# A change to a kernel

A Trainium2 kernel in raw Bass. Each change is traced through the code before it is run; then its result is given, and at the end why.

## The inputs

From the reference program:

~~~python
D_MODEL = 1024
BATCH = 1
SEQ = 256
DEPTH = 1
DEC_BATCH = 8
DEC_SEQ = 4
PAST_LEN = 256
PAGE_SIZE = 128
HEAD_DIM = 64
H_A = 8
HKV_A = 1
G_A = H_A // HKV_A
H_IDX = 8
D_IDX = 64
TOPK_A_MAX = 256
H_B = 8
HKV_B = 2
G_B = H_B // HKV_B
MOBA_BLOCK = 256
TOPK_B = 3
D_FF = 2752
ROPE_THETA = 10000.0
EPS = 1e-6
Q_BLOCK = 128
W_QA = H_A * HEAD_DIM
W_KA = HKV_A * HEAD_DIM
W_VA = HKV_A * HEAD_DIM
W_QI = H_IDX * D_IDX
W_KI = D_IDX
W_WI = H_IDX
W_QB = H_B * HEAD_DIM
W_KB = HKV_B * HEAD_DIM
W_VB = HKV_B * HEAD_DIM
N_IN = W_QA + W_KA + W_VA + W_QI + W_KI + W_WI + W_QB + W_KB + W_VB + 2 * D_MODEL
kernel_name = "hybrid_dsa_moba_macaron_step"
_drawn_inputs = setup_inputs
def setup_inputs(seed: int = 0) -> dict:
    key = jax.random.key(seed)
    ks = jax.random.split(key, 32)
    n_pages = PAST_LEN // PAGE_SIZE
    n_used = DEC_BATCH * n_pages
    n_pool = n_used + n_used // 4
    def nrm(k, shape, scale=1.0):
        return jax.random.normal(k, shape, jnp.float32) * scale
    def gain(k, shape):
        return 1.0 + 0.01 * jax.random.normal(k, shape, jnp.float32)
    page_table = jax.random.permutation(ks[7], n_pool)[:n_used].reshape(DEC_BATCH, n_pages).astype(jnp.int32)
    return {
        "x_prompt": nrm(ks[0], (BATCH, SEQ, D_MODEL)),
        "x_sample": nrm(ks[1], (DEC_BATCH, DEC_SEQ, D_MODEL)),
        "cache_k_a": nrm(ks[2], (DEPTH, n_pool, PAGE_SIZE, HKV_A, HEAD_DIM)),
        "cache_v_a": nrm(ks[3], (DEPTH, n_pool, PAGE_SIZE, HKV_A, HEAD_DIM)),
        "cache_kidx_a": nrm(ks[4], (DEPTH, n_pool, PAGE_SIZE, D_IDX)),
        "cache_k_b": nrm(ks[5], (DEPTH, n_pool, PAGE_SIZE, HKV_B, HEAD_DIM)),
        "cache_v_b": nrm(ks[6], (DEPTH, n_pool, PAGE_SIZE, HKV_B, HEAD_DIM)),
        "page_table": page_table,
        "ffn1_norm": gain(ks[8], (DEPTH, D_MODEL)),
        "ffn1_w_in": nrm(ks[9], (DEPTH, D_MODEL, 2 * D_FF), D_MODEL ** -0.5),
        "ffn1_w_out": nrm(ks[10], (DEPTH, D_FF, D_MODEL), D_FF ** -0.5),
        "mix_norm": gain(ks[11], (DEPTH, D_MODEL)),
        "w_in": nrm(ks[12], (DEPTH, D_MODEL, N_IN), D_MODEL ** -0.5),
        "q_norm_a": gain(ks[13], (DEPTH, HEAD_DIM)),
        "k_norm_a": gain(ks[14], (DEPTH, HEAD_DIM)),
        "q_norm_b": gain(ks[15], (DEPTH, HEAD_DIM)),
        "k_norm_b": gain(ks[16], (DEPTH, HEAD_DIM)),
        "gate_bias": nrm(ks[17], (DEPTH, 2 * D_MODEL), 0.01),
        "w_up_a": nrm(ks[18], (DEPTH, H_A * HEAD_DIM, D_MODEL), (H_A * HEAD_DIM) ** -0.5),
        "w_up_b": nrm(ks[19], (DEPTH, H_B * HEAD_DIM, D_MODEL), (H_B * HEAD_DIM) ** -0.5),
        "w_out": nrm(ks[20], (DEPTH, D_MODEL, D_MODEL), D_MODEL ** -0.5),
        "ffn2_norm": gain(ks[21], (DEPTH, D_MODEL)),
        "ffn2_w_in": nrm(ks[22], (DEPTH, D_MODEL, 2 * D_FF), D_MODEL ** -0.5),
        "ffn2_w_out": nrm(ks[23], (DEPTH, D_FF, D_MODEL), D_FF ** -0.5),
    }
def setup_inputs(seed=0):
    import zlib
    import numpy as np
    out = dict(_drawn_inputs(seed))
    spreads = {}
    factors = {'ffn1_norm': 7.722,
     'mix_norm': 4.898,
     'q_norm_a': 52.953,
     'k_norm_a': 32.371,
     'q_norm_b': 56.998,
     'k_norm_b': 22.032,
     'gate_bias': 64.0,
     'ffn2_norm': 42.088}
    for name, (base, spread) in spreads.items():
        noise = np.random.default_rng([zlib.crc32(name.encode()), seed]).standard_normal(out[name].shape)
        drawn = base * np.exp(spread * noise) if base else spread * noise
        out[name] = __import__('jax').numpy.asarray(drawn.astype(out[name].dtype))
    for name, factor in factors.items():
        out[name] = (out[name] * factor).astype(out[name].dtype)
    return out
~~~

## The kernel

This version passes the check below. Parts that the changes do not touch are left out, as marked.

~~~python
from contextlib import ExitStack
import numpy as np
import concourse.bass as bass
from concourse import mybir
F32 = mybir.dt.float32
F32R = mybir.dt.float32r
BF16 = mybir.dt.bfloat16
I32 = mybir.dt.int32
ALU = mybir.AluOpType
ACT = mybir.ActivationFunctionType
AX = mybir.AxisListType.X
P = 128
EPS = 1e-6
ROPE_THETA = 10000.0
NEG = -float(2.0 ** 100)
TAKEN = -3.0e38
TAKEN_LIMIT = -2.0e38
NP_TOK, N_SEQ, N_NEW = 256, 8, 4
NS_TOK = N_SEQ * N_NEW
N = NP_TOK + NS_TOK
PAST = 256
PAGE = 128
NPG = PAST // PAGE
HD = 64
HEADS = 8
TOPK_PROMPT = NP_TOK // 4
TOPK_SAMPLE = (PAST + N_NEW) // 4
NK_S = PAST + NS_TOK
D = 1024
KB = D // P
DFF = 2752
FB = -(-DFF // P)
FTAIL = DFF - (FB - 1) * P
TC = 256
NR, NU = 3, 4
AHEAD = NU
C_ID, C_SWAP, C_BLK, C_ONE = 0, P, 2 * P, 3 * P
C_COS, C_SIN = 4 * P, 4 * P + N
C_CAUSAL = C_SIN + N
C_MASKS = C_CAUSAL + 2 * P
C_EXP = C_MASKS + NK_S
C_EXPT = C_EXP + 2 * P
C_HSEL = C_EXPT + 2 * NS_TOK
C_ALL = C_HSEL + HEADS
def shape_constants():
# ... lines 46 to 48 left out
    pos = np.concatenate([np.arange(NP_TOK), np.tile(PAST + np.arange(N_NEW), N_SEQ)]).astype(np.float32)
    ang = (pos[None, :] * inv[:, None]).astype(np.float32)
    c[:, C_COS:C_COS + N] = np.tile(np.cos(ang), (4, 1))
    c[:, C_SIN:C_SIN + N] = np.tile(np.concatenate([-np.sin(ang), np.sin(ang)]), (2, 1))
# ... lines 53 to 69 left out
def weight_plan():
    tiles, units, first = [], [], {}
    def ffn(f):
        first[f"G{f}"] = len(tiles), len(units)
        w = f"ffn{f}_w_in"
        for t in range(FB // 2):
            width = min(TC, DFF - TC * t)
            n = len(tiles)
            for c0 in (0, DFF):
                tiles.append([(0, P, 0, KB, 0, width, w, 0, c0 + TC * t)])
            for m in range(2):
                for g in range(2):
                    units.append((n + g, m * P, min(P, width - m * P), KB))
        first[f"D{f}"] = len(tiles), len(units)
        w = f"ffn{f}_w_out"
        for c in range(D // TC):
            for k0 in range(0, FB, KB):
                kb = min(KB, FB - k0)
                n = len(tiles)
                full = kb - (k0 + kb == FB)
                tiles.append([(0, P, 0, full, 0, TC, w, k0 * P, c * TC)])
                if full < kb:
                    tiles[-1].append((0, FTAIL, full, 1, 0, TC, w, (FB - 1) * P, c * TC))
                units.extend((n, m * P, P, kb) for m in range(2))
    def one(*cols):
        tiles.append([(0, P, 0, KB, a, w, "w_in", 0, s) for a, w, s in cols])
    ffn(1)
    first["P"] = len(tiles), len(units)
# ... lines 98 to 111 left out
    at = lambda m, a: [(a + qbh[2 * m + s][0], HD, qbh[2 * m + s][2]) for s in range(2)]
# ... lines 113 to 136 left out
U_QI, U_KA, U_KI, U_KB, U_VB, U_VW, U_QB, U_QA, U_GATE, U_END = 0, 4, 5, 6, 7, 8, 9, 13, 17, 33
NORMED = [U_KA, U_KB] + list(range(U_QB, U_QA + 4))
LAST_QUERY = {U_KB: 0, U_QB + 3: 1, U_QA + 3: 2}
ROTATED = [u for u in range(U_GATE) if u not in (U_VB, U_VW)]
GAIN_OF = {U_KA: 41, U_KB: 43} | {u: 42 for u in range(U_QB, U_QB + 4)} | {u: 40 for u in range(U_QA, U_QA + 4)}
GAIN_ROWS = 44
IDX, MOBA, DSA = 0, 1, 2
N_STEPS = 24
STEPS_OF_SLOT = {12 + i: [2 * i, 2 * i + 1] for i in range(4)} | {u: [u - 9] for u in range(17, U_END)}
KEY_SLOTS = {u: (2 * u - 2, 2 * u - 1) for u in range(1, 7)}
TOK_SLOT = 11
ROT_DELAY = 3
CHORE_SLOT, CHORES_PER_SLOT = 18, 3
def step_kind(m):
    kind, a = divmod(m, 8)
    return (kind, 1, a) if a < 4 else (kind, 0, a - 4) if a < 6 else (kind, 2, a - 6)
def step_heads(form, i):
    return (i // 2, [2 * (i % 2), 2 * (i % 2) + 1], 2 * P) if form == 1 else (i, [0, 1, 2, 3], P)
def out_group(m):
    kind, form, i = step_kind(m)
    g = (kind - 1) * 3 + {1: 0, 0: 1, 2: 2}[form]
    return g, i == {1: 3, 0: 1, 2: 1}[form]
def build(nc, a, o):
    tiles, units, first = weight_plan()
# ... lines 161 to 168 left out
    with ctx:
        sems = {}
        def sem(name):
            sems[name] = ctx.enter_context(nc.semaphore(name))
            return sems[name]
        here = [-(-nc.sbuf_base // 128) * 128]
        def sb(name, shape, dt=F32, at=None):
            size = int(np.prod(shape[1:])) * (2 if dt == BF16 else 4)
            where = here[0] if at is None else at
            t = nc.alloc_sbuf_tensor_at(name, shape, dt, offset=where)
            if at is None:
                here[0] += -(-size // 32) * 32
            return t, where
        def new(name, shape, dt=F32):
            return sb(name, shape, dt)[0]
        raw = new("raw", [P, NR, KB, TC])
        whi = new("whi", [P, NU, KB, P], F32R)
        wlo = new("wlo", [P, NU, KB, P], F32R)
# ... lines 187 to 189 left out
        hhi, at_h = sb("hhi", [P, FB, N], F32R)
        hlo = new("hlo", [P, FB, N], F32R)
        blk = lambda i: at_h + i * N * 4
        xtok, _ = sb("xtok", [P, 3, D], at=at_h)
        qi, _ = sb("qi", [P, 4, N], at=blk(0))
        qb, _ = sb("qb", [P, 4, N], at=blk(4))
        qa, _ = sb("qa", [P, 4, N], at=blk(8))
        bhi, _ = sb("bhi", [P, 4, N], F32R, at=blk(0))
        blo, _ = sb("blo", [P, 4, N], F32R, at=blk(12))
        ahi, _ = sb("ahi", [P, 4, N], F32R, at=blk(4))
        alo, _ = sb("alo", [P, 4, N], F32R, at=blk(16))
        gates, _ = sb("gates", [P, 16, N], at=blk(20))
        kv, _ = sb("kv", [P, 5, N], at=blk(36))
        roots, _ = sb("roots", [P, 2, N], at=blk(41))
        masksb, _ = sb("masksb", [NS_TOK, NK_S], BF16, at=blk(43))
        expb, _ = sb("expb", [NS_TOK, 2 * P], BF16, at=blk(43) + 2 * NK_S)
        kt, at_kt = sb("kt", [P, 3, N_SEQ, PAST])
        ytok, _ = sb("ytok", [P, 3, D], at=at_kt)
        mhi, _ = sb("mhi", [P, KB, N], F32R, at=blk(36))
        mlo, _ = sb("mlo", [P, KB, N], F32R, at=at_kt)
# ... lines 210 to 216 left out
        tmp = new("tmp", [P, 2, 1, N])
        act_tmp = new("act_tmp", [P, 2, 1, N])
        rms, ssq = act_tmp[:, 0, 0, :], act_tmp[:, 1, 0, :]
        rstd = new("rstd", [P, N])
        sq_block = (act_tmp[:, 0, 0, :], rstd[:, :])
        eps_col = new("eps_col", [P, 16])
# ... lines 223 to 225 left out
        rows, _ = sb("rows", [GAIN_ROWS, P], at=at_att)
# ... lines 227 to 247 left out
        ps = [ctx.enter_context(nc.psum_tensor(f"ps{i}", [P, 512], F32)) for i in range(8)]
        zloc = ([qi[:, i, :] for i in range(4)] + [kv[:, i, :] for i in range(5)]
                + [qb[:, i, :] for i in range(4)] + [qa[:, i, :] for i in range(4)])
        KT_OF = {IDX: 0, MOBA: 1, DSA: 2}
        Q_OF = {IDX: qi, MOBA: qb, DSA: qa}
        K_OF = {IDX: kv[:, 1, :], MOBA: kv[:, 2, :], DSA: kv[:, 0, :]}
        c_ = lambda at, n, rows_=P: cst[0:rows_, at:at + n]
        raw_in = [sem(f"raw_in{i}") for i in range(NR)]
        up_b_done, a_gated, b_gated, x_rest_in = [sem(s) for s in "up_b_done a_gated b_gated x_rest_in".split()]
        (const_in, consts_in, x_in, rows_in, ptab_in, pages_in, out_done, gains_T, gains_ready, scaled_gains, masks_ready,
         xT_done, x_ready, squares_ready, ms_done, root_ready, rstd_ready, scaled, n_hi, n_lo,
         w_hi, w_lo, unit_done, gate_scaled, up_scaled, silu_done, pair_free, prod_ready, h_hi, h_lo, down_evac, keysT_done, keysT_act, keysT_dve,
# ... lines 260 to 270 left out
        LOOP_TILES, LOOP_UNITS, LOOP_PAIRS = 6, 12, 6
        G_LOOPS = FB // 2 // 3
        G_HEAD = 2
        D_LOOPS = D // TC // 2
        FIRST_SPLITS = {4: (0,), 7: (1,), 8: (2, 3)}
        MS_AFTER = (2, 1)
        MS_BANK = (7, 0, 7)
        BANKS_FREE = 3
        DOWN_FREE = 3
        UP_A_BANK = (0, 1, 4, 5)
        UP_B_BANK = (7, 6, 2, 3)
        KEYS_BANK = (3, 0)
        def landed_per_turn(n):
            return landed[n + LOOP_TILES] - landed[n]
        def keys_of(g):
            return kt[:, g // 4, :, :].rearrange("p b k -> p (b k)")[:, (g % 4) * 512:(g % 4 + 1) * 512]
        def index_among(u, those):
            return those.index(u)
        def sample_columns(ap, kind, s):
            order = "p (b s m t) -> p s m b t" if kind == MOBA else "p (b m s t) -> p s m b t"
            return ap.rearrange(order, b=N_SEQ, m=4, s=2, t=N_NEW)[:, s]
        def z_bank(u):
            return (6, 7, 1, 2)[u] if u < 4 else 6 + u % 2
        def last_of_bank(u):
            return u - 2 if u >= 6 else u - 4
        def out_views(t, bank, kind, form):
            if form < 2:
                return [(t[:, :, form * P:(form + 1) * P], bank[:, :].rearrange("p (m q) -> p m q", m=4))]
            halves = [slice(s * HD, (s + 1) * HD) for s in range(2)]
            return [(t[h, :, NP_TOK:N].rearrange("p m (b t) -> p m b t", t=N_NEW),
                     sample_columns(bank[h, 0:2 * P], kind, s)) for s, h in enumerate(halves)]
        block = ctx.enter_context(nc.Block())
        @block.sync
        def _(sp):
            def load(n, it=None, turns=1):
                if n >= NR:
                    free = max(tile_split[n - NR + LOOP_TILES * i] - LOOP_UNITS * i for i in range(turns))
                    free = free if it is None else free + LOOP_UNITS * it
                    sp.wait_ge(w_hi, free)
                    sp.wait_ge(w_lo, free)
                for p0, np_, k0, nk, c0, w, name, r0, s0 in tiles[n]:
                    src = a[name][r0:r0 + nk * np_, :]
                    if it is None:
                        src = src[:, s0:s0 + w]
                    else:
                        step = tiles[n + LOOP_TILES][0][8] - tiles[n][0][8]
                        src = src[:, bass.ds(it * step + s0, w)]
                    sp.dma_start(raw[p0:p0 + np_, n % NR, k0:k0 + nk, c0:c0 + w],
                                 src.rearrange("(k p) c -> p k c", p=np_)).then_inc(raw_in[n % NR], 16)
            sp.dma_start(xtok[0:NS_TOK, 2, :], a["x_sample"].rearrange("b t d -> (b t) d")).then_inc(x_in, 16)
            for cols, x_part_in in ((slice(0, D // 2), x_in), (slice(D // 2, D), x_rest_in)):
                sp.dma_start(xtok[:, 0:2, cols], a["x_prompt"].rearrange("b (t p) d -> p (b t) d", p=P)[:, :, cols])\
                    .then_inc(x_part_in, 16)
            for f in (1, 2):
                g0, d0 = first[f"G{f}"][0], first[f"D{f}"][0]
                for n in range(LOOP_TILES):
                    load(g0 + n)
                with sp.Fori(0, G_LOOPS - 1) as it:
                    for n in range(LOOP_TILES):
                        load(g0 + LOOP_TILES + n, it, G_LOOPS - 1)
                for n in range(G_LOOPS * LOOP_TILES, 2 * (FB // 2)):
                    load(g0 + n)
                with sp.Fori(0, D_LOOPS) as it:
                    for n in range(LOOP_TILES):
                        load(d0 + n, it, D_LOOPS)
                if f == 1:
                    for n in range(first["P"][0], first["G2"][0]):
                        load(n)
            yp, ys = o["y_prompt"].rearrange("b (t p) d -> p (b t) d", p=P), o["y_sample"].rearrange("b t d -> (b t) d")
            for k0, k1 in ((0, 4), (4, 6), (6, KB)):
                sp.wait_ge(y_ready, k1)
                cols = slice(k0 * P, k1 * P)
                sp.dma_start(yp[:, :, cols], ytok[:, 0:2, cols]).then_inc(out_done, 16)
                sp.dma_start(ys[:, cols], ytok[0:NS_TOK, 2, cols]).then_inc(out_done, 16)
            sp.wait_ge(out_done, 16 * 16)
        @block.gpsimd
        def _(pool):
            pool_ops = [0]
            def squares(r, ready, base):
                n = pool_ops[0]
                for k in range(KB + 1):
                    if k < KB:
# ... lines 353 to 355 left out
                        dst = sq_block[k % 2] if k else ssq
                        nc.gpsimd.tensor_tensor(dst, x[:, k, :], x[:, k, :], ALU.mult).then_inc(pool_chain, 1)
                    if k >= 2:
                        pool.wait_ge(pool_chain, n + 2 * k - 2)
# ... lines 360 to 362 left out
            squares(0, x_ready, 0)
            nc.gpsimd.dma_start(ptab[:], a["page_table"].rearrange("a b -> (a b)")[None, :]).then_inc(ptab_in, 16)
            pool.wait_ge(ptab_in, 16)
            n_pool = a["cache_k_a"].shape[1]
# ... lines 367 to 381 left out
            def sample_queries(kind):
                if kind == IDX:
                    pool.wait_ge(keysT_done, 12)
                    nc.gpsimd.memset(qz[:], 0.0).then_inc(qz_zero, 1)
                    pool.wait_ge(qz_zero, 1)
                for s in range(2):
                    half = slice(s * HD, (s + 1) * HD)
                    dst = sample_columns(qz[half, kind, :], kind, s)
                    src = Q_OF[kind][half, :, NP_TOK:N].rearrange("p m (b t) -> p m b t", t=N_NEW)
                    nc.gpsimd.tensor_copy(dst, src).then_inc(qz_ready, 1)
                    pool.wait_ge(qz_ready, 2 * kind + s + 1)
            def weigh(m):
                kind, form, i = step_kind(m)
                nh, w = {1: (2, 2 * P), 0: (4, P), 2: (1, NK_S)}[form]
                pool.wait_ge(rinv_ready, m - 7)
                pool.wait_ge(soft_done, m + 1)
                pv = probs[:, m % 2, 0:nh * w].rearrange("p (h k) -> p h k", h=nh)
                r = rinv[:, 4 * m:4 * m + nh].unsqueeze(2).to_broadcast([P, nh, w])
                nc.gpsimd.tensor_tensor(pv, pv, r, ALU.mult).then_inc(probs_ready, 1)
# ... lines 401 to 431 left out
        def _(act):
            act.dma_start(cst[:, 0:P], a["constants"][:, 0:P]).then_inc(const_in, 16)
            act.dma_start(rows[:], a["gain_rows"]).then_inc(rows_in, 16)
            def split_hi(v, it=0):
                n, c0, w, nk = units[v]
                step = 0 if isinstance(it, int) else landed_per_turn(n)
                act.wait_ge(raw_in[n % NR], landed[n] + step * it)
                if v >= NU:
                    act.wait_ge(unit_done, v - NU + 1 + LOOP_UNITS * it)
                nc.scalar.activation(whi[:, v % NU, 0:nk, 0:w], raw[:, n % NR, 0:nk, c0:c0 + w], ACT.Copy)\
                    .then_inc(w_hi, 1)
            preloads = [0]
            def preload(function):
                c = 5 + preloads[0]
                preloads[0] += 1
                nc.scalar.activation(eps_col[:, c:c + 1], eps_col[:, 0:1], function)
            def root(r):
                act.wait_ge(ms_done, r + 1)
                nc.scalar.activation(rms, ps[MS_BANK[r]][:, 0:N], ACT.Sqrt, bias=eps_col[:, 0:1]).then_inc(root_ready, 1)
            def norm_hi(r, k, it=0):
                act.wait_ge(scaled, KB * r + k + 1 + 4 * it)
                at = slice(k, k + 1) if isinstance(it, int) else bass.ds(4 * it + k, 1)
                nc.scalar.activation(nhi[:, at, :], tmp[:, k % 2, :, :], ACT.Copy).then_inc(n_hi, 1)
            for k in range(KB + 1):
                if k < KB:
# ... lines 457 to 463 left out
                    act.dma_start(cst[:, P:], a["constants"][:, P:]).then_inc(consts_in, 16)
            act.wait_ge(masks_ready, 1)
            def pair(f, p, it=0):
                v = first[f"G{f}"][1] + 2 * p + 1
                gp = (f - 1) * FB + p
                w = units[v][2]
                if p == 0:
                    split_hi(v - 1 + AHEAD)
                    split_hi(v + AHEAD)
                    preload(ACT.Sqrt)
                    root(0 if f == 1 else 2)
                    preload(ACT.Silu)
                act.wait_ge(gate_scaled, gp + 1 + LOOP_PAIRS * it)
                nc.scalar.activation(act_tmp[0:w, p % 2, 0, :], act_tmp[0:w, p % 2, 0, :], ACT.Silu).then_inc(silu_done, 1)
                if p:
                    split_hi(v - 1 + AHEAD, it)
                    split_hi(v + AHEAD, it)
                act.wait_ge(prod_ready, gp + 1 + LOOP_PAIRS * it)
                at = slice(p, p + 1) if isinstance(it, int) else bass.ds(LOOP_PAIRS * it + p, 1)
                nc.scalar.activation(hhi[0:w, at, :], tmp[0:w, p % 2, :, :], ACT.Copy).then_inc(h_hi, 1)
            def gate_up(f):
                for p in range(G_HEAD):
                    pair(f, p)
                with act.Fori(0, G_LOOPS) as it:
                    for p in range(G_HEAD, G_HEAD + LOOP_PAIRS):
                        pair(f, p, it)
                for p in range(G_HEAD + G_LOOPS * LOOP_PAIRS, FB):
                    pair(f, p)
            def down_turn(it):
                v0 = first["D1"][1]
                for j in range(LOOP_UNITS):
                    if j % 6 >= 4:
                        norm_hi(1, 2 * (j // 6) + j % 6 - 4, it)
                    split_hi(v0 + j + AHEAD, it)
# ... lines 498 to 534 left out
            def outputs_hi(m):
                if 8 <= m - 2 < N_STEPS and out_group(m - 2)[1]:
                    g = out_group(m - 2)[0]
                    kind, form, _ = step_kind(m - 2)
                    act.wait_ge(pv_done, m - 2 - 8 + 1)
                    dst_t = bhi if kind == MOBA else ahi
                    for dst, src in out_views(dst_t, ps[5 - g % 2], kind, form):
                        ins = nc.scalar.activation(dst, src, ACT.Copy)
                    ins.then_inc(out_hi, 1)
            for u in range(U_END):
# ... lines 545 to 548 left out
                if u == TOK_SLOT:
# ... lines 550 to 554 left out
                    for name, c0, w in (("k_a", 0, 64), ("kidx", 64, 64), ("k_b", 128, 128), ("v_b", 256, 128), ("v_a", 384, 64)):
                        act.dma_start(o[f"new_{name}_p"], tok[:, 0:2, c0:c0 + w]).then_inc(out_done, 16)
                        act.dma_start(o[f"new_{name}_s"], tok[0:NS_TOK, 2, c0:c0 + w]).then_inc(out_done, 16)
                split_hi(vp + u + AHEAD)
                for m in STEPS_OF_SLOT.get(u, []):
# ... lines 560 to 563 left out
                if u - 1 in NORMED:
                    i = index_among(u - 1, NORMED)
                    act.wait_ge(zms_done, i + 1)
                    if i >= 2:
                        act.wait_ge(zn_ready, i - 1)
                    nc.scalar.activation(roots[:, i % 2, :], ps[5][:, 0:N], ACT.Sqrt, bias=eps_col[:, 0:1]).then_inc(zroot_ready, 1)
                    if i == len(NORMED) - 1:
                        preload(ACT.Exp)
                if u in NORMED:
# ... lines 573 to 575 left out
                    if i >= 2:
                        act.wait_ge(zms_done, i - 1)
                    nc.scalar.activation(act_tmp[:, i % 2, 0, :], z, ACT.Square).then_inc(zsq_ready, 1)
                    act.wait_ge(zsq_ready, i + 1)
                    nc.scalar.activation(z, z, ACT.Copy, scale=gains[:, GAIN_OF[u]:GAIN_OF[u] + 1]).then_inc(zg_ready, 1)
# ... lines 581 to 589 left out
            def gate(j):
                for b in (j, 8 + j):
                    act.wait_ge(z_ready, U_GATE + b + 1)
                    nc.scalar.activation(gates[:, b, :], gates[:, b, :], ACT.Sigmoid,
                                         bias=gains[:, 24 + b:25 + b]).then_inc(sig_ready, 1)
# ... lines 595 to 600 left out
            for j in range(8):
                split_hi(vu + j + AHEAD)
                act.wait_ge(m_scaled, j + 1)
                nc.scalar.activation(mhi[:, j, :], tmp[:, j % 2, 0, :], ACT.Copy).then_inc(m_hi, 1)
                if j < 4:
                    gate(j + 4)
# ... lines 607 to 616 left out
        def _(dve):
            chained = [0]
            def link(ins):
                chained[0] += 1
                ins.then_inc(dve_chain, 1)
                dve.wait_ge(dve_chain, chained[0])
            def split_lo(v, it=0):
                n, c0, w, nk = units[v]
                dve.wait_ge(w_hi, v + 1 + LOOP_UNITS * it)
                nc.vector.tensor_tensor(wlo[:, v % NU, 0:nk, 0:w], raw[:, n % NR, 0:nk, c0:c0 + w],
                                        whi[:, v % NU, 0:nk, 0:w].bitcast(F32), ALU.subtract).then_inc(w_lo, 1)
            nc.vector.memset(eps_col[:, 0:1], EPS).then_inc(masks_ready, 1)
            nc.vector.memset(eps_col[:, 1:2], 0.0).then_inc(pair_free, BANKS_FREE)
            nc.vector.memset(eps_col[:, 2:3], 0.0).then_inc(down_evac, DOWN_FREE)
            dve.wait_ge(gains_T, 1)
            nc.vector.tensor_copy(gains[:], ps[0][:, 0:GAIN_ROWS]).then_inc(gains_ready, 1)
            dve.wait_ge(gains_ready, 1)
            for c in (40, 42):
                nc.vector.tensor_scalar(gains[:, c:c + 1], gains[:, c:c + 1], HD ** -0.5, None, ALU.mult).then_inc(scaled_gains, 1)
            def scale(r, k, ready, base, it=0):
                dve.wait_ge(ready, base + k + 1 + 4 * it)
                if isinstance(it, int):
                    at, g = slice(k, k + 1), slice(8 * r + k, 8 * r + k + 1)
                    if k >= 2:
                        dve.wait_ge(n_lo, KB * r + k - 1)
                else:
                    at, g = bass.ds(4 * it + k, 1), bass.ds(4 * it + 8 * r + k, 1)
                    dve.wait_ge(n_lo, KB * r + k - 1 + 4 * it)
                nc.vector.tensor_scalar(tmp[:, k % 2, :, :], x[:, at, :], gains[:, g], None, ALU.mult).then_inc(scaled, 1)
            def norm_lo(r, k, it=0):
                dve.wait_ge(n_hi, KB * r + k + 1 + 4 * it)
                at = slice(k, k + 1) if isinstance(it, int) else bass.ds(4 * it + k, 1)
                nc.vector.tensor_tensor(nlo[:, at, :], tmp[:, k % 2, :, :], nhi[:, at, :].bitcast(F32),
                                        ALU.subtract).then_inc(n_lo, 1)
            def inverse_rms(r):
                dve.wait_ge(root_ready, r + 1)
                link(nc.vector.reciprocal(rstd[:], rms))
# ... lines 654 to 661 left out
            nc.vector.tensor_copy(idb[:], c_(C_ID, P)).then_inc(masks_ready, 1)
            nc.vector.tensor_copy(causalb[:], c_(C_CAUSAL, 2 * P)).then_inc(masks_ready, 1)
            def pair(f, p, it=0):
                v = first[f"G{f}"][1] + 2 * p + 1
                gp = (f - 1) * FB + p
                w = units[v][2]
                if p == 0:
                    split_lo(v - 1 + AHEAD)
                    split_lo(v + AHEAD)
                    inverse_rms(0 if f == 1 else 2)
                dve.wait_ge(unit_done, v + 1 + LOOP_UNITS * it)
                nc.vector.tensor_tensor(act_tmp[0:w, p % 2, 0, :], ps[2 * (p % 3)][0:w, 0:N], rstd[0:w, :],
                                        ALU.mult).then_inc(gate_scaled, 1)
                if gp >= 2:
                    dve.wait_ge(h_lo, gp - 1 + LOOP_PAIRS * it)
                nc.vector.tensor_tensor(tmp[0:w, p % 2, 0, :], ps[2 * (p % 3) + 1][0:w, 0:N], rstd[0:w, :],
                                        ALU.mult).then_inc(pair_free, 1)
                if p:
                    split_lo(v - 1 + AHEAD, it)
                dve.wait_ge(silu_done, gp + 1 + LOOP_PAIRS * it)
                dve.wait_ge(pair_free, gp + 1 + BANKS_FREE + LOOP_PAIRS * it)
                nc.vector.tensor_tensor(tmp[0:w, p % 2, 0, :], act_tmp[0:w, p % 2, 0, :], tmp[0:w, p % 2, 0, :],
                                        ALU.mult).then_inc(prod_ready, 1)
                if p:
                    split_lo(v + AHEAD, it)
                dve.wait_ge(h_hi, gp + 1 + LOOP_PAIRS * it)
                at = slice(p, p + 1) if isinstance(it, int) else bass.ds(LOOP_PAIRS * it + p, 1)
                nc.vector.tensor_tensor(hlo[0:w, at, :], tmp[0:w, p % 2, :, :], hhi[0:w, at, :].bitcast(F32),
                                        ALU.subtract).then_inc(h_lo, 1)
            def gate_up(f):
                for p in range(G_HEAD):
                    pair(f, p)
                with dve.Fori(0, G_LOOPS) as it:
                    for p in range(G_HEAD, G_HEAD + LOOP_PAIRS):
                        pair(f, p, it)
                for p in range(G_HEAD + G_LOOPS * LOOP_PAIRS, FB):
                    pair(f, p)
            def down_turn(f, it, q0=0):
                v0 = first[f"D{f}"][1] + 6 * q0
                for j in range(LOOP_UNITS):
                    q, i = divmod(j, 6)
                    if i >= 4:
                        m = i - 4
                        dve.wait_ge(unit_done, v0 + j + 1 + LOOP_UNITS * it)
                        k = 2 * (q0 + q) + m
                        xk = x[:, k:k + 1, :] if isinstance(it, int) else x[:, bass.ds(4 * it + k, 1), :]
                        bank = ps[(6, 4)[q % 2] + m]
                        nc.vector.scalar_tensor_tensor(xk, bank[:, 0:N].unsqueeze(1), 0.5, xk, ALU.mult, ALU.add)\
                            .then_inc(down_evac, 1)
                        if f == 1:
                            scale(1, k, down_evac, DOWN_FREE, it)
                            norm_lo(1, k, it)
                    if f == 1 and i == 4:
                        continue
                    if f == 1 and i == 5:
                        split_lo(v0 + j - 1 + AHEAD, it)
                    if v0 + j + AHEAD < len(units):
                        split_lo(v0 + j + AHEAD, it)
                    if f == 2 and i == 2 and q0 + q:
                        for k in (2 * (q0 + q) - 2, 2 * (q0 + q) - 1):
                            y_out(k)
# ... lines 723 to 728 left out
            def top_k(work, rounds, final, mask, kind_final):
                r = work.shape[0]
                def one_round(n):
                    link(nc.vector.max(best[0:r, :], work[:]))
                    if n == rounds - 1 and kind_final:
                        link(nc.vector.memset(best[0:r, kind_final:8], TAKEN))
                    link(nc.vector.match_replace(work[:], best[0:r, :], work[:], TAKEN))
                def finish():
                    link(nc.vector.tensor_scalar(work[:], work[:], TAKEN_LIMIT, NEG, ALU.is_gt, ALU.mult))
                    nc.vector.tensor_tensor(final[:], work[:], mask, ALU.add).then_inc(sel_ready, 1)
                return [lambda n=n: one_round(n) for n in range(rounds)] + [finish]
# ... lines 740 to 742 left out
            def attend(m):
                if 8 <= m < N_STEPS:
                    kind, form, i = step_kind(m)
                    nh, w = {1: (2, 2 * P), 0: (4, P), 2: (1, NK_S)}[form]
                    dve.wait_ge(logits_done, m + 1)
                    nc.vector.tensor_reduce(nmax[:, 4 * m:4 * m + nh], ps[m % 2][:, 0:nh * w].rearrange("p (h k) -> p h k", h=nh),
                                            AX, ALU.max, negate=True).then_inc(max_done, 1)
                if m == 8:
                    dve.wait_ge(score_ps, 2)
                    nc.vector.tensor_tensor(acc_s[:], ps[3][0:NS_TOK, 0:NK_S], c_(C_MASKS, NK_S, NS_TOK), ALU.add)\
                        .then_inc(score_ready, 1)
                    dve.wait_ge(score_ready, 1)
# ... lines 755 to 775 left out
            def outputs_lo(m):
                if 8 <= m - 2 < N_STEPS and out_group(m - 2)[1]:
                    g = out_group(m - 2)[0]
                    kind, form, _ = step_kind(m - 2)
                    dve.wait_ge(out_hi, g + 1)
                    lo_t, hi_t = (blo, bhi) if kind == MOBA else (alo, ahi)
                    for (dst, src), (hi, _) in zip(out_views(lo_t, ps[5 - g % 2], kind, form),
                                                   out_views(hi_t, ps[5 - g % 2], kind, form)):
                        ins = nc.vector.tensor_tensor(dst, src, hi.bitcast(F32), ALU.subtract)
                    ins.then_inc(out_lo, 1)
            for u in range(U_END):
# ... lines 787 to 801 left out
                if u < U_GATE:
                    w = units[vp + u][2]
                    nc.vector.tensor_tensor(zloc[u][0:w], bank[0:w, 0:N], rstd[0:w, :], ALU.mult).then_inc(z_ready, 1)
                else:
                    nc.vector.tensor_tensor(gates[:, u - U_GATE, :], bank[:, 0:N], rstd[:], ALU.mult).then_inc(z_ready, 1)
                if u:
                    split_lo(vp + u + AHEAD)
# ... lines 809 to 841 left out
            def merged_lo(j):
                dve.wait_ge(m_hi, j + 1)
                nc.vector.tensor_tensor(mlo[:, j, :], tmp[:, j % 2, 0, :], mhi[:, j, :].bitcast(F32), ALU.subtract).then_inc(m_lo, 1)
            def gate_b(j):
                dve.wait_ge(sig_ready, 2 * j + 2)
                dve.wait_ge(up_b_done, j + 1)
                nc.vector.tensor_tensor(gates[:, 8 + j, :], gates[:, 8 + j, :], ps[UP_B_BANK[j % 4]][:, 0:N],
                                        ALU.mult).then_inc(b_gated, 1)
# ... lines 850 to 854 left out
            for j in range(8):
                dve.wait_ge(unit_done, vu + j + 1)
                nc.vector.tensor_tensor(gates[:, j, :], gates[:, j, :], ps[UP_A_BANK[j % 4]][:, 0:N],
                                        ALU.mult).then_inc(a_gated, 1)
                dve.wait_ge(a_gated, j + 1)
                dve.wait_ge(b_gated, j + 1)
                nc.vector.tensor_tensor(tmp[:, j % 2, 0, :], gates[:, j, :], gates[:, 8 + j, :], ALU.add).then_inc(m_scaled, 1)
                if j < 6:
                    split_lo(vu + j + AHEAD)
# ... lines 864 to 869 left out
            for j in range(8):
                dve.wait_ge(unit_done, vo + j + 1)
                nc.vector.tensor_tensor(x[:, j, :], ps[7 - j % 2][:, 0:N], x[:, j, :], ALU.add).then_inc(o_evac, 1)
                scale(2, j, o_evac, 0)
# ... lines 874 to 879 left out
            def y_out(k):
                dve.wait_ge(yT_done, k + 1)
                bank = ps[k % 2]
                nc.vector.tensor_copy(ytok[:, 0:2, k * P:(k + 1) * P], bank[:, 0:2 * P].rearrange("p (t c) -> p t c", t=2))
                nc.vector.tensor_copy(ytok[0:NS_TOK, 2, k * P:(k + 1) * P], bank[0:NS_TOK, 2 * P:3 * P]).then_inc(y_ready, 1)
            for turn in range(D_LOOPS):
                down_turn(2, 0, 2 * turn)
            for k in range(KB - 2, KB):
                y_out(k)
        @block.tensor
        def _(pe):
            def unit(v, out, xs, it=0, kl=None, start=True, stop=True, wait_x=None, done=None):
                n, c0, w, nk = units[v]
                pe.wait_ge(w_lo, v + 1 + LOOP_UNITS * it)
                ks = range(nk) if kl is None else kl
                for i, k in enumerate(ks):
                    if wait_x:
                        wait_x(k)
                    hi, lo, r = xs(k)
                    h, l = whi[0:r, v % NU, k, 0:w], wlo[0:r, v % NU, k, 0:w]
                    nc.tensor.matmul(out[0:w, 0:N], h, hi, start=start and i == 0, stop=False)
                    nc.tensor.matmul(out[0:w, 0:N], h, lo, start=False, stop=False)
                    ins = nc.tensor.matmul(out[0:w, 0:N], l, hi, start=False, stop=stop and i == len(ks) - 1)
                ins.then_inc(unit_done if done is None else done, 1)
            ident = c_(C_ID, P)
            pe.wait_ge(const_in, 16)
            pe.wait_ge(rows_in, 16)
            nc.tensor.transpose(ps[0][:, 0:GAIN_ROWS], rows[:], cst[0:GAIN_ROWS, C_ID:C_ID + GAIN_ROWS]).then_inc(gains_T, 1)
            for k in range(KB):
                if k == 0:
# ... lines 910 to 919 left out
            def mean_square(r):
                if r == 0:
                    pe.wait_ge(consts_in, 16)
                pe.wait_ge(squares_ready, r + 1)
                nc.tensor.matmul(ps[MS_BANK[r]][:, 0:N], c_(C_ONE, P), ssq, start=True, stop=True).then_inc(ms_done, 1)
            normed = lambda k: (nhi[:, k, :], nlo[:, k, :], P)
            def pair(f, p, it=0, r=None):
                v = first[f"G{f}"][1] + 2 * p
                pe.wait_ge(pair_free, (f - 1) * FB + p + 1 + LOOP_PAIRS * it)
                for g in range(2):
                    wait_x = (lambda k: pe.wait_ge(n_lo, KB * r + k + 1)) if r is not None and g == 0 else None
                    unit(v + g, ps[2 * (p % 3) + g], normed, it, wait_x=wait_x)
                    if p < G_HEAD and 2 * p + g == MS_AFTER[f - 1]:
                        mean_square((0, 2)[f - 1])
            def gate_up(f, r):
                for p in range(G_HEAD):
                    pair(f, p, r=r if p == 0 else None)
                with pe.Fori(0, G_LOOPS) as it:
                    for p in range(G_HEAD, G_HEAD + LOOP_PAIRS):
                        pair(f, p, it)
                for p in range(G_HEAD + G_LOOPS * LOOP_PAIRS, FB):
                    pair(f, p)
            def down_turn(f, it, q0=0, between=None):
                v = first[f"D{f}"][1] + 6 * q0
                for q in range(2):
                    pe.wait_ge(down_evac, KB * (f - 1) + 2 * (q0 + q) + DOWN_FREE - 2 + 4 * it)
                    for t in range(3):
                        pe.wait_ge(h_lo, (f - 1) * FB + min(FB, KB * (t + 1)))
                        for m in range(2):
                            xs = lambda k, t=t: (hhi[0:FTAIL if KB * t + k == FB - 1 else P, KB * t + k, :],
                                                 hlo[0:FTAIL if KB * t + k == FB - 1 else P, KB * t + k, :],
                                                 FTAIL if KB * t + k == FB - 1 else P)
                            unit(v + 6 * q + 2 * t + m, ps[(6, 4)[q] + m], xs, it, start=t == 0, stop=t == 2)
                        if between:
                            between(3 * q + t, it)
            def keys_T(g):
                if g == 0:
                    pe.wait_ge(pages_in, 16 * 7 * N_SEQ * NPG)
                if g == 1:
                    pe.wait_ge(root_ready, 2)
                if g >= 2:
                    pe.wait_ge((keysT_act, keysT_dve)[g % 2], g // 2)
                for j in range(4):
                    ins = nc.tensor.transpose(ps[KEYS_BANK[g % 2]][:, j * P:(j + 1) * P], kraw[:, g // 4, (g % 4) * 4 + j, :], ident)
                ins.then_inc(keysT_done, 1)
# ... lines 965 to 1010 left out
            def sample_scores():
                pe.wait_ge(wexp_ready, 2)
                for g in range(2):
                    pe.wait_ge(soft_done, 6 + g + 1)
                    nc.tensor.matmul(ps[3][0:NS_TOK, 0:NK_S], wexp[:, g, :], probs[:, g, 0:NK_S],
                                     start=g == 0, stop=g == 1).then_inc(score_ps, 1)
# ... lines 1017 to 1151 left out
            def y_T(k):
                pe.wait_ge(down_evac, DOWN_FREE + KB + k + 1)
                if k >= 2:
                    pe.wait_ge(y_ready, k - 1)
                for t in range(3):
                    r = P if t < 2 else NS_TOK
                    ins = nc.tensor.transpose(ps[k % 2][0:r, t * P:(t + 1) * P], x[:, k, t * P:t * P + r], ident)
                ins.then_inc(yT_done, 1)
            def y_T_before(q):
                for k in (2 * q - 2, 2 * q - 1):
                    y_T(k)
# ... lines 1163 to 1166 left out
INPUTS = ("x_prompt x_sample cache_k_a cache_v_a cache_kidx_a cache_k_b cache_v_b page_table ffn1_w_in "
          "ffn1_w_out w_in w_up_a w_up_b w_out ffn2_w_in ffn2_w_out").split()
WIDE_GAINS = "ffn1_norm mix_norm ffn2_norm gate_bias".split()
HEAD_GAINS = "q_norm_a k_norm_a q_norm_b k_norm_b".split()
LAYER_WEIGHTS = "ffn1_w_in ffn1_w_out w_in w_up_a w_up_b w_out ffn2_w_in ffn2_w_out".split()
def kernel(**inputs):
# ... lines 1173 to 1176 left out
    for name in INPUTS:
        v = np.ascontiguousarray(inputs[name])
        arrays[f"in_{name}"] = v
        a[name] = nc.dram_tensor(f"in_{name}", v.shape, mybir.dt.from_np(v.dtype), kind="ExternalInput").ap()
# ... lines 1181 to 1183 left out
    rows += [np.tile(np.asarray(inputs[n]).reshape(1, HD), (1, 2)) for n in HEAD_GAINS]
    arrays["in_gain_rows"] = np.ascontiguousarray(np.concatenate(rows))
    a["gain_rows"] = nc.dram_tensor("in_gain_rows", (GAIN_ROWS, P), F32, kind="ExternalInput").ap()
    arrays["in_constants"] = shape_constants()
    a["constants"] = nc.dram_tensor("in_constants", (P, C_ALL), F32, kind="ExternalInput").ap()
# ... lines 1189 to 1193 left out
    for name, shape in returned:
        t = nc.dram_tensor(f"out_{name}", shape, F32, kind="ExternalOutput").ap()
# ... lines 1196 to 1204 left out
~~~

## The check

Each version is built for the chip and then run in the instruction-level simulator with its race detector on. The run must end, and the outputs must be finite and agree with the reference within bounds. A version can fail by a data race, a semaphore race, a deadlock, NaN or inf, wrong values, a read of memory that it has not written, or a refusal by the build. The simulator fills memory that was never written with NaN and refuses most reads of bytes that still belong to an earlier tile.

## Change 1, to the kernel above

~~~diff
--- before.py
+++ after.py
@@ -72,14 +72,17 @@
     def ffn(f):
         first[f"G{f}"] = len(tiles), len(units)
         w = f"ffn{f}_w_in"
-        for t in range(FB // 2):
-            width = min(TC, DFF - TC * t)
+        for t in range(FB // 2 - 1):
             n = len(tiles)
             for c0 in (0, DFF):
-                tiles.append([(0, P, 0, KB, 0, width, w, 0, c0 + TC * t)])
+                tiles.append([(0, P, 0, KB, 0, TC, w, 0, c0 + TC * t)])
             for m in range(2):
                 for g in range(2):
-                    units.append((n + g, m * P, min(P, width - m * P), KB))
+                    units.append((n + g, m * P, P, KB))
+        for c0, width in (((FB - 2) * P, P), ((FB - 1) * P, FTAIL)):
+            n = len(tiles)
+            tiles.append([(0, P, 0, KB, g * width, width, w, 0, g * DFF + c0) for g in range(2)])
+            units.extend((n, m * P, P, KB) for m in range(2 * width // P))
         first[f"D{f}"] = len(tiles), len(units)
         w = f"ffn{f}_w_out"
         for c in range(D // TC):
@@ -89,7 +92,7 @@
                 full = kb - (k0 + kb == FB)
                 tiles.append([(0, P, 0, full, 0, TC, w, k0 * P, c * TC)])
                 if full < kb:
-                    tiles[-1].append((0, FTAIL, full, 1, 0, TC, w, (FB - 1) * P, c * TC))
+                    tiles[-1] += [(s * FTAIL, FTAIL, full, 1, 0, TC, w, (FB - 1) * P, c * TC) for s in range(2)]
                 units.extend((n, m * P, P, kb) for m in range(2))
     def one(*cols):
         tiles.append([(0, P, 0, KB, a, w, "w_in", 0, s) for a, w, s in cols])
@@ -146,7 +149,7 @@
 KEY_SLOTS = {u: (2 * u - 2, 2 * u - 1) for u in range(1, 7)}
 TOK_SLOT = 11
 ROT_DELAY = 3
-CHORE_SLOT, CHORES_PER_SLOT = 18, 3
+CHORE_SLOT, CHORES_PER_SLOT = 20, 3
 def step_kind(m):
     kind, a = divmod(m, 8)
     return (kind, 1, a) if a < 4 else (kind, 0, a - 4) if a < 6 else (kind, 2, a - 6)
@@ -289,6 +292,8 @@
         def sample_columns(ap, kind, s):
             order = "p (b s m t) -> p s m b t" if kind == MOBA else "p (b m s t) -> p s m b t"
             return ap.rearrange(order, b=N_SEQ, m=4, s=2, t=N_NEW)[:, s]
+        def last_of_pair(f, p):
+            return first[f"G{f}"][1] + min(2 * p + 1, 2 * FB - 2)
         def z_bank(u):
             return (6, 7, 1, 2)[u] if u < 4 else 6 + u % 2
         def last_of_bank(u):
@@ -464,9 +469,9 @@
                     act.dma_start(cst[:, P:], a["constants"][:, P:]).then_inc(consts_in, 16)
             act.wait_ge(masks_ready, 1)
             def pair(f, p, it=0):
-                v = first[f"G{f}"][1] + 2 * p + 1
+                v = last_of_pair(f, p)
                 gp = (f - 1) * FB + p
-                w = units[v][2]
+                w = P if p < FB - 1 else FTAIL
                 if p == 0:
                     split_hi(v - 1 + AHEAD)
                     split_hi(v + AHEAD)
@@ -475,8 +480,9 @@
                     preload(ACT.Silu)
                 act.wait_ge(gate_scaled, gp + 1 + LOOP_PAIRS * it)
                 nc.scalar.activation(act_tmp[0:w, p % 2, 0, :], act_tmp[0:w, p % 2, 0, :], ACT.Silu).then_inc(silu_done, 1)
+                if 0 < p < FB - 1:
+                    split_hi(v - 1 + AHEAD, it)
                 if p:
-                    split_hi(v - 1 + AHEAD, it)
                     split_hi(v + AHEAD, it)
                 act.wait_ge(prod_ready, gp + 1 + LOOP_PAIRS * it)
                 at = slice(p, p + 1) if isinstance(it, int) else bass.ds(LOOP_PAIRS * it + p, 1)
@@ -662,21 +668,23 @@
             nc.vector.tensor_copy(idb[:], c_(C_ID, P)).then_inc(masks_ready, 1)
             nc.vector.tensor_copy(causalb[:], c_(C_CAUSAL, 2 * P)).then_inc(masks_ready, 1)
             def pair(f, p, it=0):
-                v = first[f"G{f}"][1] + 2 * p + 1
+                v = last_of_pair(f, p)
                 gp = (f - 1) * FB + p
-                w = units[v][2]
+                bank, up_bank, w, up = ps[2 * (p % 3)], ps[2 * (p % 3) + 1], P, slice(0, P)
+                if p == FB - 1:
+                    up_bank, w, up = bank, FTAIL, slice(FTAIL, 2 * FTAIL)
                 if p == 0:
                     split_lo(v - 1 + AHEAD)
                     split_lo(v + AHEAD)
                     inverse_rms(0 if f == 1 else 2)
                 dve.wait_ge(unit_done, v + 1 + LOOP_UNITS * it)
-                nc.vector.tensor_tensor(act_tmp[0:w, p % 2, 0, :], ps[2 * (p % 3)][0:w, 0:N], rstd[0:w, :],
+                nc.vector.tensor_tensor(act_tmp[0:w, p % 2, 0, :], bank[0:w, 0:N], rstd[0:w, :],
                                         ALU.mult).then_inc(gate_scaled, 1)
                 if gp >= 2:
                     dve.wait_ge(h_lo, gp - 1 + LOOP_PAIRS * it)
-                nc.vector.tensor_tensor(tmp[0:w, p % 2, 0, :], ps[2 * (p % 3) + 1][0:w, 0:N], rstd[0:w, :],
+                nc.vector.tensor_tensor(tmp[0:w, p % 2, 0, :], up_bank[up, 0:N], rstd[up, :],
                                         ALU.mult).then_inc(pair_free, 1)
-                if p:
+                if 0 < p < FB - 1:
                     split_lo(v - 1 + AHEAD, it)
                 dve.wait_ge(silu_done, gp + 1 + LOOP_PAIRS * it)
                 dve.wait_ge(pair_free, gp + 1 + BANKS_FREE + LOOP_PAIRS * it)
@@ -686,7 +694,8 @@
                     split_lo(v + AHEAD, it)
                 dve.wait_ge(h_hi, gp + 1 + LOOP_PAIRS * it)
                 at = slice(p, p + 1) if isinstance(it, int) else bass.ds(LOOP_PAIRS * it + p, 1)
-                nc.vector.tensor_tensor(hlo[0:w, at, :], tmp[0:w, p % 2, :, :], hhi[0:w, at, :].bitcast(F32),
+                dst = hlo[:, at, :] if p < FB - 1 else hhi[FTAIL:2 * FTAIL, at, :]
+                nc.vector.tensor_tensor(dst, tmp[0:w, p % 2, :, :], hhi[0:w, at, :].bitcast(F32),
                                         ALU.subtract).then_inc(h_lo, 1)
             def gate_up(f):
                 for p in range(G_HEAD):
@@ -899,8 +908,14 @@
                     h, l = whi[0:r, v % NU, k, 0:w], wlo[0:r, v % NU, k, 0:w]
                     nc.tensor.matmul(out[0:w, 0:N], h, hi, start=start and i == 0, stop=False)
                     nc.tensor.matmul(out[0:w, 0:N], h, lo, start=False, stop=False)
-                    ins = nc.tensor.matmul(out[0:w, 0:N], l, hi, start=False, stop=stop and i == len(ks) - 1)
-                ins.then_inc(unit_done if done is None else done, 1)
+                    ins = nc.tensor.matmul(out[0:w, 0:N], l, hi, start=False, stop=stop and done is not False and i == len(ks) - 1)
+                if done is not False:
+                    ins.then_inc(unit_done if done is None else done, 1)
+            def tail_block(v, out):
+                n, _, _, nk = units[v]
+                nc.tensor.matmul(out[:, 0:N], whi[:, v % NU, nk - 1, :], hhi[:, FB - 1, :], start=False, stop=False)
+                nc.tensor.matmul(out[:, 0:N], wlo[0:FTAIL, v % NU, nk - 1, :], hhi[0:FTAIL, FB - 1, :],
+                                 start=False, stop=True).then_inc(unit_done, 1)
             ident = c_(C_ID, P)
             pe.wait_ge(const_in, 16)
             pe.wait_ge(rows_in, 16)
@@ -926,7 +941,7 @@
             def pair(f, p, it=0, r=None):
                 v = first[f"G{f}"][1] + 2 * p
                 pe.wait_ge(pair_free, (f - 1) * FB + p + 1 + LOOP_PAIRS * it)
-                for g in range(2):
+                for g in range(2 if p < FB - 1 else 1):
                     wait_x = (lambda k: pe.wait_ge(n_lo, KB * r + k + 1)) if r is not None and g == 0 else None
                     unit(v + g, ps[2 * (p % 3) + g], normed, it, wait_x=wait_x)
                     if p < G_HEAD and 2 * p + g == MS_AFTER[f - 1]:
@@ -946,10 +961,11 @@
                     for t in range(3):
                         pe.wait_ge(h_lo, (f - 1) * FB + min(FB, KB * (t + 1)))
                         for m in range(2):
-                            xs = lambda k, t=t: (hhi[0:FTAIL if KB * t + k == FB - 1 else P, KB * t + k, :],
-                                                 hlo[0:FTAIL if KB * t + k == FB - 1 else P, KB * t + k, :],
-                                                 FTAIL if KB * t + k == FB - 1 else P)
-                            unit(v + 6 * q + 2 * t + m, ps[(6, 4)[q] + m], xs, it, start=t == 0, stop=t == 2)
+                            hidden = lambda k, t=t: (hhi[:, KB * t + k, :], hlo[:, KB * t + k, :], P)
+                            unit(v + 6 * q + 2 * t + m, ps[(6, 4)[q] + m], hidden, it, start=t == 0, stop=t == 2,
+                                 kl=range(KB if t < 2 else FB - 1 - 2 * KB), done=None if t < 2 else False)
+                            if t == 2:
+                                tail_block(v + 6 * q + 2 * t + m, ps[(6, 4)[q] + m])
                         if between:
                             between(3 * q + t, it)
             def keys_T(g):
~~~

### Trace

**Step 1. Hunks in order.**
- `weight_plan`, `ffn`: ten regular gate/up column tiles are kept. Tiles 20 and 21 become two-piece tiles holding gate and up side by side. Units per gate/up phase change.
- Down tail: the 64 tail rows are loaded a second time into raw partitions 64:128.
- `CHORE_SLOT` goes from 18 to 20.
- `last_of_pair` is new.
- ACT `pair`: `v`, `w` and one conditional split.
- DVE `pair`: bank and partition choice for p = 21; the low part goes to `hhi[FTAIL:2 * FTAIL]`.
- PE: `done=False`, new `tail_block`, one unit for p = 21, new operands in `down_turn`.

**Step 2. The plan in numbers.** DFF = 2752, FB = 22, FTAIL = 64, FB // 2 = 11. For f = 1, `range(FB // 2 - 1)` gives tiles 0..19 and units 0..39, ordered (n,0), (n+1,0), (n,128), (n+1,128). Tile 20 then holds gate 20 in columns 0:128 and up 20 in 128:256, with unit 40 = (20, 0) and unit 41 = (20, 128). Tile 21 holds gate tail in 0:64 and up tail in 64:128, with unit 42 = (21, 0). D1 starts at tile 22, unit 43. The old plan had units 40..43 as (20,0), (21,0), (20,128), (21,128). The new order is therefore no longer the regular one.

**Step 3. Unit counts across pairs.** Are splits and waits consecutive? Pair p splits units 2p+4 and 2p+5. Pair 20 has v = 41 and splits 44 and 45. Pair 21 has v = min(43, 42) = 42, skips `v - 1 + AHEAD`, and splits 46. `down_turn` begins at 43 + 0 + 4 = 47. PE issues units 40 and 41 for pair 20 and only 42 for pair 21, and consumers wait `unit_done` 43. The counts run without a gap, so no deadlock appears here.

**Step 4. Who splits units 40 to 43?** `with act.Fori(0, G_LOOPS)` has G_LOOPS = 11 // 3 = 3, with p = 2..7 in its body. On turn 0 it splits units 8..19, on turn 1 units 20..31, on turn 2 units 32..43. In `split_hi`, `n, c0, w, nk = units[v]` is evaluated once, from the first-turn unit; only semaphore values carry `it`. So on turn 2, units 40..43 use the entries of units 16..19: (8,0), (9,0), (8,128), (9,128). The raw slots are 2, 0, 2, 0 and the columns 0, 0, 128, 128.

The new plan needs (slot 2, 0), (slot 2, 128), (slot 0, 0) and, for unit 43, D1's first unit at slot 1, column 0. Three of four do not match.

**Step 5. The waits on turn 2.** `act.wait_ge(raw_in[n % NR], landed[n] + step * it)` with `step = landed[n + 6] - landed[n]`. The definition of `landed` is left out; its use here is that of a running count of 16 per piece on the slot's semaphore.
- Unit 40, slot 2: tiles 2, 5, 8 give 48; step 32; turn 2 waits for 48 + 64 = 112. Tiles 2..17 of this slot supply 96. Tile 20 has two pieces, so it ends at 128.
- Unit 41, slot 0: tiles 0, 3, 6, 9 give 64; turn 2 waits for 128. Tiles 0..18 supply 112 and tile 21 ends at 144.

Both waits sit halfway through two DMAs that SP issues back to back with `.then_inc(raw_in[n % NR], 16)` and no wait between. Can either DMA's increments meet the wait? The Trainium skill's DMA page says completion is not FIFO per issuing engine, and that two DMAs in flight on one semaphore can fill each other's count. So 112 may come from piece one, piece two, or a mixture. Nothing else on ACT waits for 128 before unit 40 is read. The suspicion stands: the wait can be met by different increments.

**Step 6. Does the data suffer as well?** Unit 41 reads raw slot 0 columns 0:128, which is both pieces of tile 21, after only half the count: the read is unordered with a DMA write. Unit 42 reads slot 2 columns 128:256, piece two of tile 20, again after 112.

Reuse is also loose. `tile_split` is left out; if it names the end of each tile's planned units, tile 20 is released at 42. SP may then load tile 23 into slot 2 while ACT still reads that slot for unit 42, which is beyond the count. These are data races following the bad waits.

**Step 7. Values, if timing were kind.** Slot 41 % 4 = 1 would hold the tail weights and slot 42 % 4 = 2 the up weights of block 20. PE would then multiply pair 20's gate by tail weights, and pair 21 would take rows of up 20. Unit 43 would be split from stale columns of slot 0 rather than D1's first tile. The outputs would be wrong, though finite. `split_lo` takes the same static indices, so it agrees with the mistaken read and repairs nothing.

**Step 8. SP's own loop.** Does it handle two-piece tiles? Fori(0, 2) covers tiles 6..17, all single-piece; tiles 18..21 are loaded by the static `range(G_LOOPS * LOOP_TILES, 2 * (FB // 2))`, with the bound 22 still right. In D1's loop the three-piece tail tiles are 24, 27, 30 and 33, all in slot 0 and repeated every turn, so that slot's `landed_per_turn` of 96 is uniform. This closes.

**Step 9. Tail arithmetic.** Row 64:128 of `whi` holds the duplicated tail weights, loaded at p0 = 64 by `(s * FTAIL, FTAIL, full, 1, ...)`. Block 21 of `hhi` holds high in 0:64 and low in 64:128. The first matmul gives whi·hi + whi·lo and the second gives wlo·hi, so all three products are present. `h_lo` of 22·f orders the DVE write before it. The group stays open because `done=False` suppresses stop, and `tail_block` closes it.

**Step 10. Operand legality in DVE.** `up_bank[64:128]` is PSUM and `rstd[64:128]` is the sole SBUF tensor input, so the skill's rule on two SBUF inputs in different quadrants does not apply. The low subtraction reads `tmp[0:64]` and `hhi[0:64]`, both starting at partition 0, and writes partition 64. Gate and up share bank 0, read by DVE after `unit_done`; one `pair_free` still follows. These are sound.

**Step 11. Chores.** `CHORE_SLOT` moves work within `U_GATE..U_END`; its consumers are in left-out lines, so nothing is concluded.

**Step 12. Weighing.** The irregular final units fall inside the third turn of a hardware loop whose indices and step come from regular units. The earliest fault is unit 40's wait for 112 on `raw_in[2]`, which either of two unordered DMAs can meet, on every schedule. Data races on `raw` at units 41 and 42 come next, then wrong values. The forecast is a semaphore race, with a data race on `raw` as the nearest alternative report.

Verdict before the run: it fails with a semaphore race (chance of passing: 3 in 100).

### Result

The version failed with a semaphore race.

~~~text
SemaphoreRace: Activation (I-1094) waits for semaphore $102 raw_in2 >= 112, which can be met by SP (I-197) (incremented it to 112) and also by SP (I-198) (incremented it to 128): on hardware the wait may pass after either.
~~~

## Trying a fix

Steps 4 and 5 found this: `raw_in2 >= 112` is unit 40's wait on the third turn, computed from unit 16, and the increments to 112 and 128 are tile 20's two pieces. `split_hi` and `split_lo` must leave the loop before units 40 to 43.

~~~diff
--- before.py
+++ after.py
@@ -491,8 +491,8 @@
                 for p in range(G_HEAD):
                     pair(f, p)
-                with act.Fori(0, G_LOOPS) as it:
+                with act.Fori(0, G_LOOPS - 1) as it:
                     for p in range(G_HEAD, G_HEAD + LOOP_PAIRS):
                         pair(f, p, it)
-                for p in range(G_HEAD + G_LOOPS * LOOP_PAIRS, FB):
+                for p in range(G_HEAD + (G_LOOPS - 1) * LOOP_PAIRS, FB):
                     pair(f, p)
             def down_turn(it):
@@ -701,8 +701,8 @@
                 for p in range(G_HEAD):
                     pair(f, p)
-                with dve.Fori(0, G_LOOPS) as it:
+                with dve.Fori(0, G_LOOPS - 1) as it:
                     for p in range(G_HEAD, G_HEAD + LOOP_PAIRS):
                         pair(f, p, it)
-                for p in range(G_HEAD + G_LOOPS * LOOP_PAIRS, FB):
+                for p in range(G_HEAD + (G_LOOPS - 1) * LOOP_PAIRS, FB):
                     pair(f, p)
             def down_turn(f, it, q0=0):
~~~

Two turns split units 8 to 31; pairs 14 to 21 then take their own plan entries, so unit 40 waits for 128 on `raw_in2` and unit 42 for 144 on `raw_in0`. PE may keep three turns, since its loop ends at regular unit 39. Semaphore totals stay equal. The remaining risks are the moved chores, the left-out definition of `tile_split` and the new tail arithmetic, none of which this run reached. A pass is likely. Chance of passing: 77 in 100.

The patched version passed the check.

The pass confirms that ACT and DVE may leave the loop one turn early, in both feed-forwards. It does not test either hunk alone, and the version was not run on a chip. The patch cures the fault; it gives up one turn of each loop, written out as six pairs. The try's "is unit 40's wait" names the first of two on ACT: unit 42 computes the same count. Its 128 and 144 rest on the left-out `landed`. The try's "none of which this run reached" is false for `tile_split`: every load from tile 3 on waits for a count taken from it, and SP had already issued both pieces of tile 20.

## Why change 1 failed

A wait for a count proves that the counted DMAs have landed only when every increment outside the count is ordered after the wait or after the counted increments. The message reports that the increment to 128 is ordered after neither; the Trainium skill's DMA page gives the mechanism. The original plan had one DMA per gate/up tile, so the third turn's extrapolated count meant that the whole tile had landed, and slot reuse waited on `w_hi` and `w_lo`.

A chip would be harmed: unit 40's weights may not have landed when ACT reads them.

The trace in hindsight. The forecast was right. Step 5 decided it with its counts for `raw_in[2]`, and step 4 found the cause beneath it, the static `units[v]` inside the loop.

Step 1 is false in "ten regular gate/up column tiles are kept": ten trips append two each, so twenty, tiles 0..19, as step 2 has it. Step 7 is false in "pair 20's gate by tail weights": `unit(v + g, ps[2 * (p % 3) + g], normed, it, wait_x=wait_x)` puts unit 41 in the odd bank, so the tail weights would have gone into pair 20's up, while its gate, unit 40, reads the slot and columns that it needs.

The result settles step 5's question for `raw_in[2]`. The races of step 6 and the wrong values of step 7 were not run past the stop. The patched version removes their cause: units 32 to 43 are split outside the loop from their own entries of the plan. Its pass also bears out the arithmetic of step 9 within the check's bounds. Step 6's reuse argument rests on the left-out `tile_split`, step 5's on the left-out `landed`; step 11 concluded nothing.

To carry over. When a tile loaded by one DMA becomes two on the same semaphore, recompute each loop-extrapolated wait for every turn and check that it equals the full count of the tile that the turn reads. Check too that the static unit table still matches the units that each turn stands for.
